# A change to a kernel

A Trainium2 kernel in raw Bass. Each change is traced through the code before it is run; then its result is given, and at the end why.

## The inputs

From the reference program:

~~~python
D_MODEL = 1024
BATCH = 1
SEQ = 512
DEPTH = 1
MIX_WIDTH = D_MODEL
MLSTM_WIDTH = D_MODEL // 2
MLSTM_HEADS = 4
MLSTM_HEAD_DIM = MLSTM_WIDTH // MLSTM_HEADS
CHUNK = 64
CONV_WIDTH = 4
POOL_WIDTH = MIX_WIDTH - MLSTM_WIDTH
POOL_WINDOWS = (2, 4, 8, 16)
POOL_GROUP = POOL_WIDTH // len(POOL_WINDOWS)
N_IN = 4 * MLSTM_WIDTH + 2 * MLSTM_HEADS + POOL_WIDTH
MEM_LEN = 256
XATTN_HEADS = 4
XATTN_HEAD_DIM = D_MODEL // XATTN_HEADS
N_EXPERTS = 16
N_GROUPS = 4
EXPERTS_PER_GROUP = N_EXPERTS // N_GROUPS
TOP_K = 2
D_EXPERT = D_MODEL // 4
MOE_BLOCK = 128
DEEPNORM_ALPHA = (2 * DEPTH) ** 0.25
DEEPNORM_BETA = (8 * DEPTH) ** -0.25
LN_EPS = 1e-5
GRID_W = 64
CTX_LEN = 256
N_MIXERS = 3
HY_ORDER = 2
HY_FILTER_WIDTH = 64
HY_EMB_DIM = 33
HY_INNER_MLPS = 2
HY_DECAY_TARGET = 1e-2
HY_SHORT_DECAY_PCT = 0.3
HY_LONG_DECAY_PCT = 1.5
RW_HEAD_DIM = 64
RW_HEADS = D_MODEL // RW_HEAD_DIM
RW_DECAY_LORA = max(32, int(round(1.8 * D_MODEL ** 0.5 / 32)) * 32)
RW_GN_EPS = 64e-5
def setup_inputs(seed=0):
    out = dict(first_inputs(seed))
    for name, value in second_inputs(seed + 1).items():
        if name != "x":
            out[name + "_2"] = value
    return out
def setup_inputs(seed=0):
    import zlib
    import numpy as np
    out = dict(_drawn_inputs(seed))
    spreads = {}
    factors = {'b_i': 64.0,
     'head_norm_g': 4.231,
     'router_bias': 2.877,
     'ln_moe_b': 2.857,
     'hy_b_in_2': 3.639,
     'hy_conv_b_2': 3.456,
     'hy_f_b1_2': 2.795,
     'hy_f_freq_2': 8.0,
     'hy_b_out_2': 3.732,
     'pool_scale': 3.311}
    for name, (base, spread) in spreads.items():
        noise = np.random.default_rng([zlib.crc32(name.encode()), seed]).standard_normal(out[name].shape)
        drawn = base * np.exp(spread * noise) if base else spread * noise
        out[name] = __import__('jax').numpy.asarray(drawn.astype(out[name].dtype))
    for name, factor in factors.items():
        out[name] = (out[name] * factor).astype(out[name].dtype)
    return out
~~~

## The kernel

This version passes the check below. Parts that the changes do not touch are left out, as marked.

~~~python
from contextlib import ExitStack
import concourse.bass as bass
from concourse import mybir
P = 128
D = 1024
KD = D // P
S = 512
ST = S // P
MEM = 256
HEADS = 4
DH = 128
XDH = 256
NE = 16
NGRP = 4
FE = 256
FF = 2048
EPG = NE // NGRP
BLOCKS = 7
ORDER1 = [0, 1, 3, 4, 2, 6, 7, 5, 9, 10, 8, 11]
CAP = 64
POOLW = (2, 4, 8, 16)
HW = 64
EMB = 33
UNIT = 2048
COLS = UNIT // KD
RING = 12
ALPHA = 2.0 ** 0.25
LN_EPS = 1e-5
MOD_EPS = 1e-6
NEG = -1.0e30
F32 = mybir.dt.float32
ALU = mybir.AluOpType
ACT = mybir.ActivationFunctionType
AX = mybir.AxisListType.X
STREAM = [("in", 10), ("mix", 4), ("xkv", 8), ("xq", 4), ("xo", 4), ("mod", 24), ("hyin", 12), ("hyout", 4)]
BASE = {}
_n = 0
for _name, _units in STREAM:
    BASE[_name] = _n
    _n += _units
UNITS = _n
VECS = [("conv", 32), ("head_g", 4), ("pool_scale", 4), ("ln_mix_g", 8), ("ln_mix_b", 8), ("ln_x_g", 8),
        ("ln_x_b", 8), ("ln_moe_g", 8), ("ln_moe_b", 8), ("mod_b", 48), ("ln_g2", 16), ("ln_b2", 16),
        ("hy_b_in", 24), ("hy_conv_w", 72), ("hy_conv_b", 24), ("hy_f_bias", 16), ("hy_b_out", 8), ("c", 8)]
VAT = {}
_n = 0
for _name, _units in VECS:
    VAT[_name] = _n
    _n += _units
NVEC = _n
TWO_PI = 6.283185307179586
PI_HI = 6.28125
PI_LO = TWO_PI - PI_HI
ROUND = 12582912.0
PI_IN = 3.1415925
class Count:
    def __init__(self, sem):
        self.sem, self.n, self.i, self.per, self.first = sem, 0, None, 0, 0
    def at(self, more=0):
        v = self.n + more
        return v if self.i is None else v + self.i * self.per
    def inc(self, ins, by=1):
        ins.then_inc(self.sem, by)
        self.n += by
    def enter(self, i, per):
        self.i, self.per, self.first = i, per, self.n
    def leave(self, rounds):
        assert self.n - self.first == self.per, (self.n - self.first, self.per)
        self.n, self.i = self.first + self.per * rounds, None
class Banks:
    def __init__(self, psum, banks, filled, emptied):
        self.psum, self.banks = psum, banks
        self.filled, self.emptied = Count(filled), Count(emptied)
    def bank(self, more=0):
        return self.psum[:, self.banks[(self.filled.n + more) % len(self.banks)], :]
def build(nc, ins, out):
    with ExitStack() as ctx:
        def sb(name, shape):
            return ctx.enter_context(nc.sbuf_tensor(name, shape, F32))
        def sem(name):
            return ctx.enter_context(nc.semaphore(name))
        ring = sb("ring", [P, RING, UNIT])
        arena = sb("arena", [P, 6, KD * S])
        psum = ctx.enter_context(nc.psum_tensor("psum", [P, 8, 512], F32))
        ones = sb("ones", [P, P])
        mean_w = sb("mean_w", [P, P])
        ident = sb("ident", [P, P])
        iota = sb("iota", [P, CAP])
        vec = sb("vec", [P, NVEC])
        fvec = sb("fvec", [HW, 4])
        fw1 = sb("fw1", [EMB, HW])
        fw2 = sb("fw2", [HW, 2, HW])
        gbias = sb("gbias", [HEADS, 2])
        wgate = sb("wgate", [P, KD, 8])
        pool16 = sb("pool16", [P, 4, 16])
        router = sb("router", [P, 2, KD, NE])
        rbias = sb("rbias", [P, NE])
        lower = sb("lower", [P, NE, NE])
        csil = sb("csil", [P, KD, 32])
        tri4 = sb("tri4", [NGRP, NGRP])
        gcol = sb("gcol", [NGRP, 8 + BLOCKS + 1])
        block_group = ctx.enter_context(nc.sbuf_tensor("block_group", [1, 8], mybir.dt.int32))
        slot1 = sb("slot1", [P, ST])
        gate_loc = sb("gate_loc", [P, ST, EPG])
        gate_blk = sb("gate_blk", [P, 8, EPG])
        modc = sb("modc", [P, 48])
        modp = sb("modp", [P, 48])
        modg = sb("modg", [P, 8])
        filt_rn = sb("filt_rn", [P, 16])
        acol = sb("acol", [P, ST, HEADS])
        tiny = sb("tiny", [P, 4, 8])
        route = sb("route", [P, 6, ST * NE])
        gates = sb("gates", [P, ST, NE])
        slot = sb("slot", [P, ST, NE + 2])
        aff = sb("aff", [P, ST, NE + 2])
        epsv = sb("epsv", [P, 1])
        def vcol(name, j):
            return vec[:, VAT[name] + j:VAT[name] + j + 1]
        def region(r, at=0, tiles=KD, width=S):
            return arena[:, r, at:at + tiles * width].rearrange("p (k n) -> p k n", k=tiles)
        dft_f = region(0).rearrange("p (a k) n -> p a k n", a=2)
        h_fwd, h_bwd = region(1, 0, ST), region(1, 2048, ST)
        h_even, h_odd = region(2, 0, ST), region(2, 2048, ST)
        k_out = region(3)
        abs_sum = region(4, 0, ST)
        mlp = region(4, 2048, 4)
        abs_tmp = region(4, 3072, 1)[:, 0, :]
        fw3 = arena[0:HW, 5, :]
        x = region(0)
        qk = region(1)
        conv = region(2)
        v_tok, o_gate = region(3, 0, ST), region(3, 2048, ST)
        u_pad = arena[:, 4, 0:528]
        pool_a = arena[:, 4, 528:1056]
        pool_b = arena[:, 4, 1056:1584]
        rows = [arena[0:HEADS, 4, 1584 + 512 * n:2096 + 512 * n] for n in range(4)]
        mixed = region(5)
        decay = region(2, 0, ST)
        hn = region(2, 2048, 4)
        mem_t, k_x = region(3, 0, KD, MEM), region(3, 2048, KD, MEM)
        v_x = region(4, 0, 2, D)
        p_exp = region(4, 2048, 4, MEM)
        p_t = region(4, 3072, 2)
        q_x, o_x = region(5), region(1)
        x_tok = region(1, 0, ST, D)
        place = region(2, 0, ST, D)
        place_t = region(5, 0, BLOCKS + 1, S)
        g_rows = [arena[0:NGRP, 5, 512 * n:512 * n + 512] for n in range(3)]
        y1 = region(3)
        iota_d = arena[:, 4, 0:D]
        silu1 = region(4, 0, 2, FE)
# ... lines 152 to 155 left out
        hid_t = region(4, 3584, 4, P)
        pos = region(5)
        h2 = region(4)
        u_hy = [region(1), region(2), region(3)]
# ... lines 160 to 168 left out
        hid2, silu2 = region(3, 0, 1, FF), region(3, 2048, 1, FF)
        hid2_t = region(4, 0, FF // P, P)
        scat = arena[:, 4, 2048:2560]
        aff_t = arena[0:NE, 4, 2560:3072]
        work_t = arena[0:NE, 4, 3072:3584]
        mask_t = arena[0:NE, 4, 3584:4096]
        hpad = arena[:, 5, 0:2 * (S + 2)].rearrange("p (b n) -> p b n", b=2)
        scratch = sb("scratch", [P, 2, S])
        last_row = scratch[:, 0, :].rearrange("p (k n) -> p k n", k=ST)
        poolw = scratch[:, 1, :].rearrange("p (k n) -> p k n", k=4)
        ln_r = ptmp = scratch
        top8 = sb("top8", [NE, 8])
        in_group4 = route[:, 2, 16:32]
        s_arrived = [sem(f"arrived{r}") for r in range(RING)]
        s_used = sem("units_used")
        s_ma, s_ea = sem("act_filled"), sem("act_emptied")
        s_md, s_ed = sem("dve_filled"), sem("dve_emptied")
        s_const = sem("pool_consts")
        s_vec = sem("vectors_in")
        s_cf = sem("dft_in")
        s_step = sem("dve_step")
        s_astep = sem("act_step")
        s_mlp = sem("mlp_arg")
        s_sin = sem("mlp_sine")
        s_hw = sem("taps_windowed")
        s_eo = sem("taps_even_odd")
        s_kst = sem("filter_stored")
        s_kout = sem("filter_copied")
        s_abs = sem("taps_abs_sum")
        s_csil = sem("c_silu")
        s_mrow = sem("mod_row_read")
        s_mm = sem("mod_columns")
        s_mread = sem("mod_columns_read")
        s_x = sem("x_in")
        s_gb = sem("gate_rows")
        s_gl = sem("gate_ln")
        s_conv = sem("conv_done")
        s_qk = sem("qk_ready")
        s_upad = sem("pool_input")
        s_pool = sem("pool_done")
        s_row = sem("rows_ready")
        s_exp = sem("decay_exp")
        s_tri = sem("decay_masked")
        s_rv = sem("inverse_var")
        s_rstd = sem("rstd")
        s_hn = sem("head_square")
        s_ho = sem("head_out")
        s_den = sem("den_abs")
        s_res = sem("residual_sum")
        s_lnc = sem("ln_centred")
        s_lnq = sem("ln_square")
        s_lnm = sem("ln_scaled")
        s_lno = sem("ln_out")
        s_mem = sem("mem_in")
        s_xs = sem("scores_shifted")
        s_xe = sem("scores_exp")
        s_xp = sem("probs_ready")
        s_pread = sem("probs_read")
        s_em = sem("den_floor")
        s_ohg = sem("gated_onehots")
        s_aff = sem("affinities")
        s_r0 = sem("logits_shifted")
        s_r1 = sem("logits_exp")
        s_gt = sem("group_masks")
        s_blk = sem("block_groups")
        s_start = sem("group_blocks")
        s_sm = sem("place_rows")
        s_pl = sem("places")
        s_iota = sem("iota_ready")
        s_slot = sem("place_columns")
        s_si1 = sem("silu1")
        s_hid = sem("hidden1")
        s_mt, s_et = sem("blk_filled"), sem("blk_emptied")
        s_my, s_ey = sem("out_filled"), sem("out_emptied")
        s_pos = sem("pos_in")
        s_px = sem("pos_added")
        s_hz = sem("hy_pad_zero")
        s_uc = sem("hy_conv")
        s_zt = sem("z_tok_ready")
        s_k = sem("spectrum_product")
        s_z1 = sem("z_next")
        s_ys = sem("hy_out_scaled")
        s_top = sem("top_ready")
        s_oh = sem("onehots")
        s_si2 = sem("silu2")
        s_hid2 = sem("hidden2")
        s_y0 = sem("y2_zero")
        s_g2 = sem("moe2_groups_a")
        s_out = sem("out_stored")
        note = {}
        block = ctx.enter_context(nc.Block())
        @block.sync
        def _(sp):
            used = Count(s_used)
            turn = [0]
            def load(src, dst_shape=None):
                slot_ = turn[0] % RING
                if used.i is not None or turn[0] >= RING:
                    sp.wait_ge(s_used, used.at(1 - RING))
                dst = ring[:, slot_, :]
                if dst_shape is not None:
                    dst = dst_shape(dst)
                sp.dma_start(dst, src).then_inc(s_arrived[slot_], 16)
                used.n += 1
                turn[0] += 1
            small = [(vec[:], ins["vecs"]), (fvec[:], ins["fvecs"]), (fw1[:], ins["fw1"]), (fw2[:], ins["fw2"]),
                     (mlp[0:EMB, 3, :], ins["zfeat"]), (gbias[:], ins["gbias"]), (wgate[:], ins["wgate"]),
                     (poolw, ins["poolw"]), (pool16[:], ins["pool16"]), (last_row, ins["last_row"]),
                     (router[:], ins["router"]), (rbias[:], ins["rbias"].broadcast_to([P, NE])),
                     (tri4[:], ins["tri4"]), (lower[:], ins["lower"].broadcast_to([P, NE, NE])), (fw3, ins["fw3"])]
            for dst, src in small:
                sp.dma_start(dst, src).then_inc(s_vec, 16)
            sp.dma_start(dft_f, ins["dft"][0:2].rearrange("a p (k n) -> p a k n", k=ST)).then_inc(s_cf, 16)
            for half in range(2):
                load(ins["window"][half])
            sp.wait_ge(s_ma, 8 * 4)
            sp.dma_start(x, ins["x"]).then_inc(s_x, 16)
            for u in range(14):
                load(ins["stream"][BASE["in"] + u])
            sp.wait_ge(s_ho, HEADS)
            sp.dma_start(mem_t, ins["mem"]).then_inc(s_mem, 16)
            for u in range(16 + 24):
                load(ins["stream"][BASE["xkv"] + u])
            sp.wait_ge(s_blk, 1)
            with sp.Fori(0, BLOCKS) as i:
                used.enter(i, RING)
                group = sp.value_load(block_group[0:1, bass.ds(i, 1)], min_val=0, max_val=NGRP - 1)
                for j in ORDER1:
                    load(ins["moe1"][group, j])
                used.leave(BLOCKS)
            turn[0] += RING * (BLOCKS - 1)
            for u in range(12):
                load(ins["stream"][BASE["hyin"] + u])
            sp.wait_ge(s_lnc, 2 * KD + 1)
            sp.dma_start(pos, ins["pos"]).then_inc(s_pos, 16)
            for order in range(2):
                for half in range(2):
                    load(ins["dft"][0])
                    load(ins["dft"][1])
                    if order == 0 and half == 0:
                        sp.wait_ge(s_kst, 16 * 4)
                    c = 2 * half + order
                    load(ins["spectra"][c, :, 0:4, :], lambda d: d.rearrange("p (k n) -> p k n", k=4))
                    load(ins["spectra"][c, :, 4:8, :], lambda d: d.rearrange("p (k n) -> p k n", k=4))
                    load(ins["dft"][2])
                    load(ins["dft"][3])
            for u in range(4):
                load(ins["stream"][BASE["hyout"] + u])
            with sp.Fori(0, NE // 2) as i:
                used.enter(i, 48)
                for name in ("w1", "w3"):
                    for k in range(KD):
                        for e in range(2):
                            load(ins[name][2 * i + e, k])
                for k in range(KD):
                    for e in range(2):
                        load(ins["w2"][2 * i + e, k].rearrange("(a p) n -> p a n", a=2),
                             lambda d: d.rearrange("p (a n) -> p a n", a=2))
                used.leave(NE // 2)
            sp.wait_ge(s_lno, 8 * 7)
            sp.dma_start(out, x).then_inc(s_out, 16)
            sp.wait_ge(s_out, 16)
        @block.gpsimd
        def _(pool):
            pool.memset(ones[:], 1.0).then_inc(s_const, 1)
            pool.memset(mean_w[:], 1.0 / D).then_inc(s_const, 1)
            pool.memset(ident[:], 0.0).then_inc(s_const, 1)
            pool.memset(csil[:], 0.0).then_inc(s_const, 1)
            pool.memset(slot[:], -1.0).then_inc(s_const, 1)
            pool.memset(aff[:], 0.0).then_inc(s_const, 1)
            pool.memset(epsv[:], 0.0).then_inc(s_const, 1)
            pool.wait_ge(s_const, 7)
            pool.affine_select(out=ident[:], in_=ident[:], compare_op=ALU.not_equal, fill=1.0, base=0,
                               pattern=[[-1, P]], channel_multiplier=1).then_inc(s_const, 1)
            pool.iota(iota[:], pattern=[[1, CAP]], base=0, channel_multiplier=0,
                      allow_small_or_imprecise_dtypes=True).then_inc(s_const, 1)
            for h in range(HEADS):
                for j in range(ST):
                    pool.wait_ge(s_exp, ST * h + j + 1)
                    blk = decay[:, j, P * j:P * j + P]
                    pool.affine_select(out=blk, in_=blk, compare_op=ALU.is_ge, fill=0.0, base=0,
                                       pattern=[[1, P]], channel_multiplier=-1).then_inc(s_tri, 1)
            pool.wait_ge(s_lnc, KD + 1)
            pool.iota(iota_d, pattern=[[1, D]], base=0, channel_multiplier=0,
                      allow_small_or_imprecise_dtypes=True).then_inc(s_iota, 1)
        @block.tensor
        def _(pe):
            bk_a = Banks(psum, [0, 1, 2, 3], s_ma, s_ea)
            bk_d = Banks(psum, [4, 5, 6, 7], s_md, s_ed)
            unit_no = Count(s_used)
            turn = [0]
            owed = []
            keep = [0]
            def begin(b):
                if b.filled.i is not None or b.filled.n >= len(b.banks):
                    pe.wait_ge(b.emptied.sem, b.filled.at(1 - len(b.banks)))
                return b.bank()
            def mm(o, lhs, rhs, start, stop, ends=None, tr=False):
                if tr:
                    ins_ = pe.transpose(o, lhs, rhs)
                else:
                    ins_ = pe.matmul(o, lhs, rhs, start=start, stop=stop)
                if ends is not None:
                    ends.filled.inc(ins_)
                elif len(owed) > keep[0]:
                    ins_.then_inc(owed.pop(0), 1)
                return ins_
            def read(b, ago=0):
                pe.wait_ge(b.emptied.sem, b.filled.at(-ago))
            def unit():
                slot_ = turn[0] % RING
                turns = turn[0] // RING + 1
                v = 16 * turns if unit_no.i is None else unit_no.i * (16 * unit_no.per // RING) + 16 * turns
                pe.wait_ge(s_arrived[slot_], v)
                turn[0] += 1
                unit_no.n += 1
                return ring[:, slot_, :]
            def used():
                owed.append(s_used)
            def enter(i, rounds, per_units, per_a, per_d):
                unit_no.enter(i, per_units)
                bk_a.filled.enter(i, per_a)
                bk_d.filled.enter(i, per_d)
                return turn[0], rounds
            def leave(entry):
                t0, rounds = entry
                for c_ in (unit_no, bk_a.filled, bk_d.filled):
                    c_.leave(rounds)
                turn[0] = t0 + unit_no.per * rounds
            def project(units, rhs, b, n=S):
                for _u in range(units):
                    w = unit()
                    for j in range(COLS // P):
                        o = begin(b)
                        for k in range(KD):
                            mm(o[:, 0:n], w[:, COLS * k + P * j:COLS * k + P * j + P], rhs[:, k, :],
                               k == 0, k == KD - 1, b if k == KD - 1 else None)
                    used()
            def project_tok(units, lhs, tiles, b):
                for _u in range(units):
                    w = unit()
                    for t in range(tiles):
                        o = begin(b)
                        for k in range(KD):
                            mm(o[:, 0:COLS], lhs[:, k, P * t:P * t + P], w[:, COLS * k:COLS * k + COLS],
                               k == 0, k == KD - 1, b if k == KD - 1 else None)
                    used()
            def to_tokens(src):
                for t in range(ST):
                    for half in range(2):
                        o = begin(bk_a)
                        for n in range(4):
                            mm(o[:, P * n:P * n + P], src[:, 4 * half + n, P * t:P * t + P], ident[:], True, True,
                               bk_a if n == 3 else None, tr=True)
            ln_no = [0]
            def summed(k):
                pe.wait_ge(s_ed, bk_d.filled.n - KD + k + 1)
            def layer_norm(src, sq, ready, tail=lambda: None):
                o = begin(bk_d)
                for k in range(KD):
                    ready(k)
                    mm(o, mean_w[:], src[:, k, :], k == 0, k == KD - 1, bk_d if k == KD - 1 else None)
                tail()
                o = begin(bk_d)
                for k in range(KD):
                    pe.wait_ge(s_lnq, KD * ln_no[0] + k + 1)
                    mm(o, mean_w[:], sq[:, k, :], k == 0, k == KD - 1, bk_d if k == KD - 1 else None)
                ln_no[0] += 1
# ... lines 437 to 447 left out
            for c in range(4):
# ... lines 449 to 457 left out
                if order == 1:
                    used()
                for r in range(8):
                    o = begin(bk_a)
# ... lines 462 to 478 left out
            def modulation(first, last):
                for u in range(first, last + (last == 24)):
                    if u < 24:
# ... lines 482 to 488 left out
                        note["mod", u] = bk_a.filled.n
                        used()
                    if u > 0:
                        pe.wait_ge(s_ea, note["mod", u - 1])
# ... lines 493 to 514 left out
            o = begin(bk_a)
            pe.wait_ge(s_row, 1)
            for t in range(ST):
                mm(o[:, HEADS * t:HEADS * t + HEADS], rows[0][:, P * t:P * t + P], ident[0:HEADS, 0:HEADS],
                   True, True, bk_a if t == ST - 1 else None, tr=True)
            pe.wait_ge(s_row, 2)
            pe.wait_ge(s_em, 1)
            for h in range(HEADS):
                pick = ident[0:HEADS, h:h + 1].broadcast_to([HEADS, P])
                o = begin(bk_a)
                mm(o, pick, rows[2], True, True, bk_a)
                pe.wait_ge(s_qk, KD)
                for j in range(ST):
                    o = begin(bk_d)
                    mm(o[:, P * j:S], qk[:, 4 + h, P * j:P * j + P], qk[:, h, P * j:S], True, True, bk_d)
                den = begin(bk_a)
                note["den", h] = bk_a.filled.n
                e_bc = begin(bk_d)
                mm(e_bc, pick, rows[3], True, True, bk_d)
                read(bk_d, 1)
                for j in range(ST):
                    mm(den[:, P * j:S], ones[:], decay[:, j, P * j:S], j == 0, j == ST - 1,
                       bk_a if j == ST - 1 else None)
                num = begin(bk_d)
                for j in range(ST):
                    mm(num[:, P * j:S], v_tok[:, j, P * h:P * h + P], decay[:, j, P * j:S], j == 0,
                       j == ST - 1, bk_d if j == ST - 1 else None)
                read(bk_d)
                o = begin(bk_d)
                mm(o, ones[:], hn[:, 0, :], True, True, bk_d)
                o = begin(bk_d)
                pe.wait_ge(s_hn, h + 1)
                mm(o, ones[:], hn[:, 1, :], True, True, bk_d)
            pe.wait_ge(s_ho, HEADS)
            project(4, mixed, bk_d)
            def keys_values():
                pe.wait_ge(s_mem, 16)
                project(4, mem_t, bk_a, MEM)
                project_tok(4, mem_t, 2, bk_a)
            layer_norm(region(1), region(2), summed, keys_values)
            pe.wait_ge(s_lno, KD)
            project(4, x, bk_a)
            read(bk_a)
            note["scores"] = bk_d.filled.n
            for h in range(HEADS):
                for t in range(ST):
                    o = begin(bk_d)
                    for i in range(2):
                        mm(o[:, 0:MEM], q_x[:, 2 * h + i, P * t:P * t + P], k_x[:, 2 * h + i, :],
                           i == 0, i == 1, bk_d if i == 1 else None)
                pe.wait_ge(s_xp, ST * (h + 1))
                for m in range(2):
                    o = begin(bk_a)
                    for t in range(ST):
                        mm(o[:, P * t:P * t + P], p_exp[:, t, P * m:P * m + P], ident[:], True, True,
                           bk_a if t == ST - 1 else None, tr=True)
                owed.append(s_pread)
                read(bk_a)
                for i in range(2):
                    o = begin(bk_a)
                    for m in range(2):
                        mm(o, v_x[:, m, P * (2 * h + i):P * (2 * h + i) + P], p_t[:, m, :], m == 0, m == 1,
                           bk_a if m == 1 else None)
            read(bk_a)
            project(4, o_x, bk_d)
            layer_norm(region(2), region(3), summed)
            pe.wait_ge(s_lno, 2 * KD)
            pe.wait_ge(s_csil, 1)
            note["router"] = bk_a.filled.n
            o = begin(bk_a)
            for t in range(ST):
                for k in range(KD):
                    mm(o[:, NE * t:NE * t + NE], x[:, k, P * t:P * t + P], router[:, 0, k, :], k == 0,
                       k == KD - 1, bk_a if t == ST - 1 and k == KD - 1 else None)
            to_tokens(x)
            bk_m = Banks(psum, [7], s_mm, None)
            mod_bank = bk_m.bank()
            bk_a.banks = [0, 1, 2, 3]
            read(bk_d)
            modulation(0, 12)
            o = begin(bk_a)
            pe.wait_ge(s_gt, 1)
            for t in range(ST):
                mm(o[0:NGRP, P * t:P * t + P], in_group4[:, 4 * t:4 * t + 4], ident[:], True, True,
                   bk_a if t == ST - 1 else None, tr=True)
            modulation(12, 16)
            o = begin(bk_a)
            pe.wait_ge(s_start, 1)
            mm(o[0:NGRP, 0:1], tri4[:], gcol[:, 0:1], True, True, bk_a)
            note["start"] = bk_a.filled.n
            modulation(16, 20)
            o = begin(bk_a)
            pe.wait_ge(s_sm, 2)
            for t in range(ST):
                mm(o[:, t:t + 1], g_rows[2][:, P * t:P * t + P], ones[0:NGRP, 0:1], True, True)
            mm(o[0:1, 8:16], ones[0:NGRP, 0:1], gcol[:, 8:16], True, True, bk_a)
            note["places"] = bk_a.filled.n
            modulation(20, 24)
            pe.wait_ge(s_pl, ST)
            o = begin(bk_a)
            for b in range(BLOCKS):
                for t in range(ST):
                    mm(o[:, EPG * b:EPG * b + EPG], place[:, t, P * b:P * b + P], gate_loc[:, t, :], t == 0,
                       t == ST - 1, bk_a if t == ST - 1 and b == BLOCKS - 1 else None)
            for b in range(BLOCKS):
                o = begin(bk_a)
                for t in range(ST):
                    mm(o[:, P * t:P * t + P], place[:, t, P * b:P * b + P], ident[:], True, True,
                       bk_a if t == ST - 1 else None, tr=True)
            read(bk_a)
            bk_t = Banks(psum, [0, 1], s_mt, s_et)
            bk_y = Banks(psum, [2, 3], s_my, s_ey)
            def gather_block(b):
                for n in range(2):
                    o = begin(bk_t)
                    for j in range(4):
                        for t in range(ST):
                            mm(o[:, P * j:P * j + P], x_tok[:, t, 512 * n + P * j:512 * n + P * j + P],
                               place[:, t, bass.ds(P * b, P)], t == 0, t == ST - 1,
                               bk_t if j == 3 and t == ST - 1 else None)
            gather_block(0)
            pe.wait_ge(s_mread, 1)
            assert not owed
            note["moe1_a"], note["moe1_d"] = bk_a.filled.n, bk_d.filled.n
            with pe.Fori(0, BLOCKS) as i:
                entry = enter(i, BLOCKS, RING, 0, 12)
                bk_t.filled.enter(i, 6)
                bk_y.filled.enter(i, 2)
                o_y = [bk_y.bank(n) for n in range(2)]
                def up(e):
                    o = begin(bk_d)
                    for k in range(KD):
                        if k % 4 == 0:
                            w = unit()
                        mm(o, x_blk[:, k, :], w[:, 512 * (k % 4):512 * (k % 4) + 512], k == 0, k == KD - 1,
                           bk_d if k == KD - 1 else None)
                        if k % 4 == 3:
                            used()
                def turned(e):
                    o = begin(bk_t)
                    pe.wait_ge(s_hid, EPG * i + e + 1)
                    for j in range(2):
                        mm(o[:, P * j:P * j + P], hid[:, e % 2, P * j:P * j + P], ident[:], True, True,
                           bk_t if j == 1 else None, tr=True)
                def down(e):
                    w = unit()
                    pe.wait_ge(s_et, bk_t.filled.at())
                    for j in range(2):
                        for n in range(2):
                            last = e == EPG - 1 and j == 1
                            mm(o_y[n], hid_t[:, 2 * (e % 2) + j, :], w[:, D * j + 512 * n:D * j + 512 * n + 512],
                               e == 0 and j == 0, last, bk_y if last else None)
                    used()
                pe.wait_ge(s_et, bk_t.filled.at())
                up(0)
                up(1)
                turned(0)
                down(0)
                up(2)
                turned(1)
                down(1)
                up(3)
                turned(2)
                down(2)
                turned(3)
                down(3)
                gather_block(i + 1)
                pe.wait_ge(s_ey, bk_y.filled.at())
                for n in range(KD):
                    o = begin(bk_d)
                    mm(o, y_blk[:, P * n:P * n + P], place_t[:, i, :], True, True, bk_d)
                assert not owed
                bk_t.filled.leave(BLOCKS)
                bk_y.filled.leave(BLOCKS)
                leave(entry)
            pe.wait_ge(s_et, bk_t.filled.n)
            layer_norm(region(3), region(1), summed)
            layer_norm(x, region(2), lambda k: pe.wait_ge(s_px, k + 1))
            pe.wait_ge(s_lno, 4 * KD)
            note["u_hy"] = bk_a.filled.n
            project(12, h2, bk_a)
            for order in range(2):
                pe.wait_ge(s_uc, 3 * KD)
                if order:
                    pe.wait_ge(s_z1, KD)
                to_tokens(u_hy[0])
                read(bk_a)
                for half in range(2):
                    cos_f, sin_f = [unit().rearrange("p (k n) -> p k n", k=ST) for _ in range(2)]
                    note["k", order, half] = [(turn[0] % RING, 16 * (turn[0] // RING + 1)),
                                              ((turn[0] + 1) % RING, 16 * ((turn[0] + 1) // RING + 1))]
                    for r in range(4):
                        for f in (cos_f, sin_f):
                            o = begin(bk_d)
                            for k in range(ST):
                                mm(o, f[:, k, P * r:P * r + P], z_tok[:, k, 512 * half:512 * half + 512],
                                   k == 0, k == ST - 1, bk_d if k == ST - 1 else None)
                    used()
                    used()
                    unit()
                    unit()
                    pe.wait_ge(s_k, 4 * (2 * order + half + 1))
                    used()
                    used()
                    inv = [unit().rearrange("p (k n) -> p k n", k=4) for _ in range(2)]
                    for n in range(4):
                        o = begin(bk_d)
                        for r in range(8):
                            mm(o, spec[:, r, P * n:P * n + P], inv[r // 4][:, r % 4, :], r == 0, r == 7,
                               bk_d if r == 7 else None)
                    used()
                    used()
            pe.wait_ge(s_z1, 2 * KD)
            note["hyout"] = bk_a.filled.n
            keep[0] = 2
            project(4, u_hy[0], bk_a)
            layer_norm(region(2), region(3), lambda k: pe.wait_ge(s_res, k + 1))
            layer_norm(x, region(3), lambda k: pe.wait_ge(s_lno, 4 * KD + k + 1))
            pe.wait_ge(s_lno, 6 * KD)
            o = begin(bk_d)
            for t in range(ST):
                for k in range(KD):
                    mm(o[:, NE * t:NE * t + NE], h2[:, k, P * t:P * t + P], router[:, 1, k, :], k == 0,
                       k == KD - 1, bk_d if t == ST - 1 and k == KD - 1 else None)
            to_tokens(h2)
            o = begin(bk_a)
            pe.wait_ge(s_aff, 1)
            for t in range(ST):
                mm(o[0:NE, P * t:P * t + P], aff[:, t, 0:NE], ident[:], True, True,
                   bk_a if t == ST - 1 else None, tr=True)
            note["aff_t"] = bk_a.filled.n
            o = begin(bk_d)
            pe.wait_ge(s_top, 1)
            for t in range(ST):
                mm(o[:, NE * t:NE * t + NE], mask_t[:, P * t:P * t + P], ident[0:NE, 0:NE], True, True,
                   bk_d if t == ST - 1 else None, tr=True)
            def gather():
                for n in range(2):
                    o = begin(bk_a)
                    for t in range(ST):
                        mm(o, onehot[:, t, :], h_tok[:, t, 512 * n:512 * n + 512], t == 0, t == ST - 1,
                           bk_a if t == ST - 1 else None)
                for n in range(2):
                    read(bk_a, 1)
                    o = begin(bk_a)
                    for j in range(4):
                        mm(o[:, P * j:P * j + P], x_sel[:, 0, 512 * n + P * j:512 * n + P * j + P], ident[:],
                           True, True, bk_a if j == 3 else None, tr=True)
            pe.wait_ge(s_oh, 1)
            gather()
            assert len(owed) == 2
            keep[0] = 0
            note["moe2_a"], note["moe2_d"] = bk_a.filled.n, bk_d.filled.n
            with pe.Fori(0, NE // 2) as i:
                entry = enter(i, NE // 2, 48, 12, 16)
                read(bk_a)
                for b in (bk_a, bk_d):
# ... lines 772 to 774 left out
                    for k in range(KD):
                        w = [unit(), unit()]
                        for n in range(4):
                            for e in range(2):
                                mm(o[n][CAP * e:CAP * e + CAP, :], x_sel_t[:, k, CAP * e:CAP * e + CAP],
                                   w[e][:, 512 * n:512 * n + 512], k == 0, k == KD - 1,
                                   b if k == KD - 1 and e == 1 else None)
                        used()
                        used()
                pe.wait_ge(s_oh, i + 2)
                gather()
# ... lines 786 to 801 left out
                for k in range(KD):
                    w = [unit(), unit()]
                    for a in range(2):
                        for n in range(2):
                            for e in range(2):
                                mm(o[n][CAP * e:CAP * e + CAP, :], hid2_t[:, 2 * k + a, CAP * e:CAP * e + CAP],
                                   w[e][:, D * a + 512 * n:D * a + 512 * n + 512], k == 0 and a == 0,
                                   k == KD - 1 and a == 1, bk_a if k == KD - 1 and a == 1 and e == 1 else None)
                    used()
                    used()
                read(bk_a)
                for n in range(KD):
                    o = begin(bk_d)
                    mm(o, y_sel[:, 0, P * n:P * n + P], scat, True, True, bk_d)
                assert len(owed) == 2
                leave(entry)
            layer_norm(region(2), region(3), lambda k: pe.wait_ge(s_res, KD + k + 1))
        @block.scalar
        def _(act):
# ... lines 821 to 824 left out
            def take():
                act.wait_ge(s_ma, bk.filled.at(1))
                o = bk.bank()
                bk.filled.n += 1
                return o
            def empty(o, dst, func=ACT.Identity, **more):
                bk.emptied.inc(act.activation(dst, o, func, **more))
            def let_go(o):
                bk.emptied.inc(act.activation(tiny[0:1, 0, 7:8], o[0:1, 0:1], ACT.Copy))
            def layer_norm(cen, sq, gain, shift, dst):
                for k in range(KD):
                    act.wait_ge(s_lnc, KD * ln_no[0] + k + 1)
                    act.activation(sq[:, k, :], cen[:, k, :], ACT.Square).then_inc(s_lnq, 1)
                yield
                rstd(ln_r[:, 1, :], ln_r[:, 0, :])
                for k in range(KD):
                    act.wait_ge(s_lnm, KD * ln_no[0] + k + 1)
                    act.activation(dst[:, k, :], cen[:, k, :], ACT.Identity, bias=shift(k), scale=gain(k))\
                       .then_inc(s_lno, 1)
                ln_no[0] += 1
            def rstd(dst, src):
                inv_var[0] += 1
                act.wait_ge(s_rv, inv_var[0])
                act.activation(dst, src, ACT.Sqrt).then_inc(s_rstd, 1)
            def whole(steps):
                for _ in steps:
                    pass
# ... lines 852 to 858 left out
            for c in range(4):
# ... lines 860 to 863 left out
                act.wait_ge(s_ea, bk.emptied.at())
                act.dma_start(ins["spectra"][c], k_out).then_inc(s_kst, 16)
            act.wait_ge(s_gb, 1)
            step.inc(act.activation(rows[2], rows[2], ACT.Exp, scale=-1.0))
# ... lines 868 to 927 left out
            def rows_of_tokens(dst):
                for t in range(ST):
                    for half in range(2):
                        empty(take(), dst[:, t, 512 * half:512 * half + 512])
            def modulation(first, last):
                for u in range(first, last):
                    if u >= 2:
                        act.wait_ge(s_mrow, u - 1)
                    o = take()
                    empty(o[:, 0:COLS], mod_row[:, u % 2, :])
# ... lines 938 to 949 left out
            o = take()
            empty(o[:, 0:EPG * BLOCKS], gate_blk[:, 0:BLOCKS, :].rearrange("p b j -> p (b j)"))
            for b in range(BLOCKS):
                empty(take(), place_t[:, b, :])
            bk_t = Banks(psum, [0, 1], s_mt, s_et)
            bk_y = Banks(psum, [2, 3], s_my, s_ey)
            def take_from(b):
                act.wait_ge(b.filled.sem, b.filled.at(1))
                o = b.bank()
                b.filled.n += 1
                return o
            def copy_from(b, dst, n=S):
                o = take_from(b)
                b.emptied.inc(act.activation(dst, o[:, 0:n], ACT.Identity))
            def gathered_block():
                for n in range(2):
                    copy_from(bk_t, x_blk[:, 4 * n:4 * n + 4, :].rearrange("p k n -> p (k n)"))
            act.wait_ge(s_pl, ST)
            gathered_block()
            with act.Fori(0, BLOCKS) as i:
                for c_ in (bk_t.filled, bk_t.emptied):
                    c_.enter(i, 6)
                for c_ in (bk_y.filled, bk_y.emptied):
                    c_.enter(i, 2)
                def gate(e):
                    act.wait_ge(s_md, 12 * i + note["moe1_d"] + e + 1)
                    o = psum[:, 4 + (note["moe1_d"] + e) % 4, :]
                    act.activation(silu1[:, e % 2, :], o[:, 0:FE], ACT.Silu).then_inc(s_si1, 1)
                def turned(e):
                    copy_from(bk_t, hid_t[:, 2 * (e % 2):2 * (e % 2) + 2, :].rearrange("p k n -> p (k n)"), 2 * P)
# ... lines 980 to 990 left out
                for c_ in (bk_t.filled, bk_t.emptied, bk_y.filled, bk_y.emptied):
                    c_.leave(BLOCKS)
            whole(layer_norm(region(3), region(1), lambda k: vcol("ln_moe_g", k), lambda k: vcol("ln_moe_b", k), x))
            whole(layer_norm(region(1), region(2), lambda k: modp[:, 8 + k:9 + k], lambda k: modc[:, k:k + 1], h2))
# ... lines 995 to 1012 left out
            def gathered():
                for n in range(2):
                    empty(take(), x_sel[:, 0, 512 * n:512 * n + 512])
                for n in range(2):
                    o = take()
                    empty(o.rearrange("p (k n) -> p k n", k=4), x_sel_t[:, 4 * n:4 * n + 4, :])
            gathered()
            with act.Fori(0, NE // 2) as i:
                bk.filled.enter(i, 12)
                bk.emptied.enter(i, 12)
                for n in range(4):
                    empty(take(), silu2[:, 0, 512 * n:512 * n + 512], ACT.Silu)
# ... lines 1025 to 1034 left out
        def _(dve):
# ... lines 1036 to 1039 left out
            def take():
                dve.wait_ge(s_md, bk.filled.at(1))
                o = bk.bank()
                bk.filled.n += 1
                return o
            def done(ins_):
                bk.emptied.inc(ins_)
            def let_go(o):
                done(dve.tensor_copy(tiny[0:1, 1, 7:8], o[0:1, 0:1]))
            def after_bank():
                dve.wait_ge(s_ed, bk.emptied.at())
            def do(ins_):
                step.inc(ins_)
            def after():
                dve.wait_ge(s_step, step.at())
            def tt(dst, a, b, op):
                return dve.tensor_tensor(dst, a, b, op)
            def ts(dst, a, s1, op0, s2=None, op1=None):
                if op1 is None:
                    return dve.tensor_scalar(dst, a, s1, None, op0)
                return dve.tensor_scalar(dst, a, s1, s2, op0, op1)
            def stt(dst, a, scal, b, op0, op1):
                return dve.scalar_tensor_tensor(out=dst, in0=a, scalar=scal, in1=b, op0=op0, op1=op1)
            def inverse_var(o, dst, scale, eps):
                done(ts(dst, o, scale, ALU.mult, eps, ALU.add))
                after_bank()
                dve.reciprocal(dst, dst).then_inc(s_rv, 1)
                inv_var[0] += 1
                dve.wait_ge(s_rstd, inv_var[0])
            def layer_norm(src, cen, eps=LN_EPS):
                o = take()
                for k in range(KD):
                    tt(cen[:, k, :], src[:, k, :], o, ALU.subtract).then_inc(s_lnc, 1)
                let_go(o)
                inverse_var(take(), ln_r[:, 0, :], 1.0, eps)
                for k in range(KD):
                    tt(cen[:, k, :], cen[:, k, :], ln_r[:, 1, :], ALU.mult).then_inc(s_lnm, 1)
                ln_no[0] += 1
# ... lines 1078 to 1288 left out
            after()
            with dve.Fori(0, BLOCKS) as i:
                bk.filled.enter(i, 12)
                bk.emptied.enter(i, 12)
                for e in range(EPG):
                    o = take()
# ... lines 1295 to 1300 left out
                for n in range(KD):
                    done(tt(y1[:, n, :], take(), y1[:, n, :], ALU.add))
                bk.filled.leave(BLOCKS)
                bk.emptied.leave(BLOCKS)
            after_bank()
            layer_norm(region(3), region(3))
            dve.wait_ge(s_pos, 16)
            for k in range(KD):
                dve.wait_ge(s_lno, 2 * KD + k + 1)
                tt(x[:, k, :], x[:, k, :], pos[:, k, :], ALU.add).then_inc(s_px, 1)
            dve.wait_ge(s_px, KD)
            dve.memset(hpad, 0.0).then_inc(s_hz, 1)
# ... lines 1313 to 1415 left out
            def one_hot(first, gated):
                for t in range(ST):
                    for e in range(2):
                        place = slot[:, t, bass.ds(first + e, 1)]
                        at = slice(CAP * e, CAP * e + CAP)
                        if gated:
                            ins_ = ts(onehot_g[:, t, at], iota[:], place, ALU.is_equal,
                                      aff[:, t, bass.ds(first + e, 1)], ALU.mult)
                        else:
                            ins_ = ts(onehot[:, t, at], iota[:], place, ALU.is_equal)
                        if t == ST - 1 and e == 1:
                            ins_.then_inc(s_ohg if gated else s_oh, 1)
            one_hot(0, False)
            with dve.Fori(0, NE // 2) as i:
                bk.filled.enter(i, 16)
                bk.emptied.enter(i, 16)
                dve.wait_ge(s_ma, 12 * i + note["moe2_a"] + 1)
                one_hot(2 * i + 2, False)
# ... lines 1434 to 1452 left out
def _constants():
# ... lines 1454 to 1480 left out
    def emb(p):
        a = p.astype(f32)[:, None] * omega[None, :]
        return np.concatenate([np.sin(a), np.cos(a)], -1)
    pos = np.concatenate([emb(t // 64), emb(t % 64)], -1)
    pool16 = np.stack([1.0 / np.minimum(np.arange(1, 17), w) for w in POOLW])
    lower = (np.arange(NE)[None, :] < np.arange(NE)[:, None])
    return {
        "dft": np.stack(dft), "last_row": last.reshape(ST, P, P).transpose(1, 0, 2), "zfeat": z.T,
        "window": window, "pos": pos.T.reshape(KD, P, S).transpose(1, 0, 2),
        "tri4": np.triu(np.ones((NGRP, NGRP)), 1),
        "pool16": np.broadcast_to(pool16, (P, 4, 16)), "lower": lower[None],
# ... lines 1492 to 1494 left out
    def slabs(w):
        n = w.shape[1] // COLS
        return w.reshape(KD, P, n, COLS).transpose(2, 1, 0, 3).reshape(n, P, UNIT)
    def cols(v):
        v = v.reshape(-1, P)
        return v.T
# ... lines 1501 to 1536 left out
def kernel(**inputs):
# ... lines 1538 to 1544 left out
    ins = {name[3:]: nc.dram_tensor(name, v.shape, F32, kind="ExternalInput").ap() for name, v in arrays.items()}
    ins["spectra"] = nc.dram_tensor("in_spectra", (4, P, 8, 512), F32, kind="Internal").ap()
    out = nc.dram_tensor("out", (P, KD, S), F32, kind="ExternalOutput").ap()
    build(nc, ins, out)
    r = run_bass_kernel_spmd(nc, [arrays], core_ids=[0])
    got = r.results[0]["out"]
    return got.transpose(2, 1, 0).reshape(1, S, D)
~~~

## The check

Each version is built for the chip and then run in the instruction-level simulator with its race detector on. The run must end, and the outputs must be finite and agree with the reference within bounds. A version can fail by a data race, a semaphore race, a deadlock, NaN or inf, wrong values, a read of memory that it has not written, or a refusal by the build. The simulator fills memory that was never written with NaN and refuses most reads of bytes that still belong to an earlier tile. The race detector takes semaphore waits and drains, with what follows from them, as order. Queue order serves between TensorE's matmuls and transposes, except in the row-tile case below; on another engine it does not order a compute instruction's write after an earlier compute instruction's read, whatever the distance. It also counts as data races, when nothing orders them, two engines on one PSUM bank and 32-partition quadrant, reads included; two matmuls from different row tiles of one tiling mode into one bank and quadrant; and two Pool instructions in which different Q7 cores both read or both write the same 16 partitions, the cores being counted from each operand's start partition. A wait on an engine's compute instruction covers its earlier compute instructions. Most reads of SBUF or PSUM bytes last written under another tensor's name are refused, padding included.

## Change 1, to the kernel above

~~~diff
--- before.py
+++ after.py
@@ -23,7 +23,7 @@
 EMB = 33
 UNIT = 2048
 COLS = UNIT // KD
-RING = 12
+RING = 6
 ALPHA = 2.0 ** 0.25
 LN_EPS = 1e-5
 MOD_EPS = 1e-6
@@ -291,16 +291,17 @@
                 load(ins["stream"][BASE["xkv"] + u])
             sp.wait_ge(s_blk, 1)
             with sp.Fori(0, BLOCKS) as i:
-                used.enter(i, RING)
+                used.enter(i, 12)
                 group = sp.value_load(block_group[0:1, bass.ds(i, 1)], min_val=0, max_val=NGRP - 1)
                 for j in ORDER1:
                     load(ins["moe1"][group, j])
                 used.leave(BLOCKS)
-            turn[0] += RING * (BLOCKS - 1)
+            turn[0] += 12 * (BLOCKS - 1)
             for u in range(12):
+                if u == RING:
+                    sp.wait_ge(s_lnc, 2 * KD + 1)
+                    sp.dma_start(pos, ins["pos"]).then_inc(s_pos, 16)
                 load(ins["stream"][BASE["hyin"] + u])
-            sp.wait_ge(s_lnc, 2 * KD + 1)
-            sp.dma_start(pos, ins["pos"]).then_inc(s_pos, 16)
             for order in range(2):
                 for half in range(2):
                     load(ins["dft"][0])
@@ -637,7 +638,7 @@
             assert not owed
             note["moe1_a"], note["moe1_d"] = bk_a.filled.n, bk_d.filled.n
             with pe.Fori(0, BLOCKS) as i:
-                entry = enter(i, BLOCKS, RING, 0, 12)
+                entry = enter(i, BLOCKS, 12, 0, 12)
                 bk_t.filled.enter(i, 6)
                 bk_y.filled.enter(i, 2)
                 o_y = [bk_y.bank(n) for n in range(2)]
~~~

### Trace

1. The hunks in order.
 - `RING = 6`: the `ring` tensor, the list `s_arrived`, every slot index `turn % RING`, every arrival count, and the release distance `1 - RING`.
 - Sync engine, first expert layer: `used.enter(i, 12)` and `turn[0] += 12 * (BLOCKS - 1)` replace forms that used `RING`.
 - Sync engine, `hyin`: the wait on `s_lnc` and the `pos` DMA into region 5 move from after the 12 loads to before load `u == 6`.
 - TensorE: `enter(i, BLOCKS, 12, 0, 12)`.

2. Space and indices. `ring` shrinks from 96 KiB to 48 KiB per partition, so space is no issue. `s_arrived` has six entries and is indexed by `turn[0] % RING`, at most 5. `note["k", ...]` takes its slots and counts from the same formula.

3. Unit numbering on the loading side. Windows are turns 0-1, in and mix 2-15, xkv to mod 16-55. The first expert loop starts at 56; 7 trips of 12 end at 140. `hyin` is 140-151. Four transform halves of 6 units take 152-175. `hyout` is 176-179, and the last loop starts at 180. Is each loop period a whole number of ring turns? 12 = 2·6 and 48 = 8·6, so slots repeat on every trip.

4. Arrival counts. `unit()` uses `unit_no.i * (16 * unit_no.per // RING) + 16 * turns`. In the first expert loop this adds 16·12//6 = 32 per trip. Trip 0, turn 56: slot 2, `turns` = 56//6+1 = 10, and loads 2, 8, ..., 56 are ten, so 160 is exact. Turn 62 is slot 2 again, 176. Trip 3, first unit: 96+160 = 256, the sixteenth load (turn 92). Trip 6, last unit: turn 67 as traced gives slot 1, `turns` 12, 192+192 = 384; the true turn 139 is load 24 of slot 1, and 24·16 = 384. The last loop adds 128 per trip for eight visits: turn 180 is slot 0, count 31·16 = 496, and trip 1 waits 624, load 39, which is turn 228. All agree.

5. Can two DMAs in flight share one arrival semaphore? The Trainium skill's DMA page warns that this lets a wait pass early. A load at turn n waits `used.at(1 - RING)` = n-5, which means unit n-6, the slot's former holder, is released. That release sits on a TensorE instruction after TensorE's wait for the former arrival. For the spectra, TensorE takes both units and waits `s_k` before `used()`, so the VectorE readers are also finished. The lines that take and read the two window units are left out; the printed loads of turns 6 and 7 wait for releases 1 and 2, and come after `sp.wait_ge(s_ma, 8 * 4)`.

6. Early phase. Does the wait on `s_ho` starve TensorE? Before it, turns 2-15 are loaded; turn 15 needs 10 releases. The in units are turns 2-11, consumed before the heads, so 10 releases come without any mix unit. After `s_ho`, turn 16 needs 11. The in projections are left out in part; no printed line makes them hold many units.

7. Mod units are turns 32-55. Turn 55 needs 50 releases, so mod units 0 to 17. The old ring needed only 44. Does TensorE reach mod 17 without anything behind `sp.wait_ge(s_blk, 1)`? It passes `s_gt`, then `s_start`, then `modulation(16, 20)`. Those waits come from VectorE routing fed by earlier TensorE results, and the units they need are ahead of the `s_blk` wait in the load queue. No expert unit is wanted before `gather_block(0)` and the loop, so no cycle forms here on the printed lines.

8. First expert loop. In trip 0 turn 56 needs 51, and in trip 6 turn 139 needs 134. TensorE takes units in the order up, up, down, up, down, up, down, down; each holds one unit, and the release rides on the next non-ending matmul. `up` takes its second unit after matmuls that used the first, and the `used()` for the first pops on the second's matmul, so at most about two units are unreleased. After `down(3)`, `gather_block(i + 1)` carries the last release before `assert not owed`. The total reaches 140.

9. The moved `pos` DMA. Would loads before it block? Turns 140-145 need 135-140 releases, all supplied by the expert loop. Turn 146 needs 141, the first `hyin` unit, which TensorE uses only after the fourth norm, which needs `s_px`, which needs `s_pos`. That cycle would close if `pos` stayed after the loads. At `u == RING` the DMA is issued before turn 146, and its own wait `s_lnc >= 17` comes from the third norm, which needs no ring unit. The cycle is cut.

10. Is region 5 free at that moment? The old order had waited for turn 151 with ring 12, 140 releases, then `s_lnc` 17. The new order waits for turn 145 with ring 6, also 140, then the same 17. For the printed reader `place_t`, the first subtraction of the third norm follows VectorE's emptying of all y1 banks and the norm matmuls, so TensorE's reads are over. The order is as strong as it was.

11. Transform halves are the tightest place. Let a half start at turn t. TensorE holds cos, sin and both spectra with no matmul between their `used()` calls and `inv = [unit() ...]`, so four releases are owed while two more units are awaited. Turn t+4 needs t-1 and turn t+5 needs t. Are all units before t released? The previous half's two `inv` releases ride on the first non-ending matmuls of this half, or on `to_tokens` at an order boundary; for t = 152 the last `hyin` release rides on `to_tokens`. So the count is exactly t, and turn t+5 passes with nothing to spare.

12. Arrival of the half's other units. Turn t and t+1 need t-5 and t-4; the previous half's inverse matmuls release up to t-2. The spectra at t+2 and t+3 need t-3 and t-2, also met before this half's first matmul. VectorE can therefore multiply and empty banks while TensorE is still in its 16 forward groups over four banks. `s_kst` concerns stores issued long before.

13. `keep[0] = 2`. After the halves 174 releases are out and 2 owed. Turn 179 needs 174, met. The `hyout` projections and later matmuls bring the count to 178, leaving `len(owed) == 2`. Turns 180-183 need 175-178, so they all load before the loop. The first matmuls at k = 0 pop the two owed, giving 180.

14. Last loop. Pair k needs releases through pair k-2, which ride on pair k-1's matmuls. Trip 1: turn 229 needs 224; at the end of trip 0 the count is 226, since the eight scatter matmuls carry `ends` and pop nothing. Mid and final trips repeat with 48 added. The final loads need nothing beyond the loop.

15. Weighing. The riskiest new waits are turn t+5 in the transform halves, closed by the earlier `inv` releases on this half's first matmuls, and the `hyin`/`pos` cycle, cut by `if u == RING`. Counts, slots and ordering hold on the printed lines; the remaining doubt lies in left-out ring users in the filter, in and modulation phases. The forecast is a pass.

Verdict before the run: it passes the check (chance of passing: 92 in 100).

### Result

The version passed the check.

## Why change 1 passed

A near version deadlocked:

~~~text
DeadlockException: Deadlock detected!
simulate(): machine quiescent with 49 timeline(s) still parked — deadlock:
  core 0 I-2709: parked on SemWait { wait: SyncWait { sync_type: semaphore, id: 171, ant_name: Some("pos_added"), wait_mode: sem_ge_imm, wait_value: Some(1), wait_reg: None }, receive_overhead_ns: 29 }
  core 0 I-310: parked on SemWait { wait: SyncWait { sync_type: semaphore, id: 106, ant_name: Some("units_used"), wait_mode: sem_ge_imm, wait_value: Some(141), wait_reg: None }, receive_overhead_ns: 0 }
[cut]
~~~

From that version to this one:

~~~diff
--- before.py
+++ after.py
@@ -299,7 +299,8 @@
             turn[0] += 12 * (BLOCKS - 1)
             for u in range(12):
+                if u == RING:
+                    sp.wait_ge(s_lnc, 2 * KD + 1)
+                    sp.dma_start(pos, ins["pos"]).then_inc(s_pos, 16)
                 load(ins["stream"][BASE["hyin"] + u])
-            sp.wait_ge(s_lnc, 2 * KD + 1)
-            sp.dma_start(pos, ins["pos"]).then_inc(s_pos, 16)
             for order in range(2):
                 for half in range(2):
~~~

The place most easily broken is the `hyin` load loop. With `RING = 6`, `load` waits `used.at(1 - RING)`, so turn n needs n-5 releases. `hyin` is turns 140-151. Turns 140-145 need 135-140, which the first expert loop supplies. Turn 146 needs 141, the release of the first `hyin` unit. TensorE takes that unit only after the norm whose `ready` waits on `s_px`, and VectorE adds `pos` only after `dve.wait_ge(s_pos, 16)`.

In the near version the `pos` DMA stood after all twelve loads. Its run shows the two ends of that cycle: a wait for `pos_added` at least 1, and a wait for `units_used` at least 141. Here `if u == RING` issues the DMA before turn 146, and its own wait, `2 * KD + 1` on `s_lnc`, comes from the third norm, which needs no ring unit.

The rule is from the code: an in-order issuing queue must not place a DMA behind a slot wait whose release comes only after work that waits for that DMA.

The transform halves hold too, without spare: `load` at t+5 needs t releases, and the earlier half's two owed releases, or the last `hyin` one, ride on matmuls issued before the `inv` units are awaited.

On a chip. No chip run of this version is shown, and a pass in the simulator leaves that open.

The trace in hindsight. The forecast was right. Step 9 decided it, naming the cycle and the count 141 that the near run printed. Step 14 is false in "Pair k needs releases through pair k-2": turn 181+2k needs 176+2k releases, which is through pair k-3, carried by pair k-2's matmuls. Its example agrees with that: turn 229 needs 224, and 226 are out. So the last loop has a pair to spare, and the conclusion stands. Steps 5, 6 and 7 rest partly on left-out filter, `in` and modulation lines; the pass settles those doubts for the simulator. Step 12 is false in "its 16 forward groups": `for r in range(4)` with `for f in (cos_f, sin_f)` makes eight groups per half, and the conclusion does not rest on the number. The other counts recompute as written, including 384 for turn 139 and 178 releases before the last loop.

To carry over. When a load ring is shortened, recompute for each load which release it now needs, and check that any other DMA queued behind it is not what that release's consumer waits for.
